# A change to a kernel

A Trainium2 kernel in raw Bass. Each change is traced through the code before it is run; then its result is given, and at the end why.

## The inputs

From the reference program:

~~~python
D_MODEL = 2048
BATCH = 1
SEQ = 512
DEPTH = 1
HEAD_DIM = D_MODEL // 16
N_HEADS_MOBA = 6
N_HEADS_FOX = 6
N_HEADS_MEM = 4
W_MOBA = N_HEADS_MOBA * HEAD_DIM
W_FOX = N_HEADS_FOX * HEAD_DIM
W_MEM = N_HEADS_MEM * HEAD_DIM
MIX_WIDTH = W_MOBA + W_FOX + W_MEM
IN_WIDTH = 4 * W_MOBA + 4 * W_FOX + N_HEADS_FOX + 2 * W_MEM
N_MEM = 256
MOBA_BLOCK = 256
MOBA_TOPK = 3
MOBA_Q_CHUNK = 16
FOX_Q_BLOCK = 128
T5_BUCKETS = 32
T5_MAX_DIST = 128
EPS = 1e-6
NEG = -1e30
kernel_name = "hybrid_moba_fox_memory_parallel_heads"
_drawn_inputs = setup_inputs
def setup_inputs(seed: int = 0) -> dict:
    key = jax.random.key(seed)
    ks = jax.random.split(key, 11)
    f32 = jnp.float32
    x = jax.random.normal(ks[0], (BATCH, SEQ, D_MODEL), f32)
    mem = jax.random.normal(ks[1], (BATCH, N_MEM, D_MODEL), f32)
    w_in = jax.random.normal(ks[2], (DEPTH, D_MODEL, IN_WIDTH), f32) * D_MODEL ** -0.5
    b_forget = 2.0 + 0.5 * jax.random.normal(ks[3], (DEPTH, N_HEADS_FOX), f32)
    w_mem_kv = jax.random.normal(ks[4], (DEPTH, D_MODEL, 2 * W_MEM), f32) * D_MODEL ** -0.5
    w_out = jax.random.normal(ks[5], (DEPTH, MIX_WIDTH, D_MODEL), f32) * MIX_WIDTH ** -0.5
    g_pre = 1.0 + 0.1 * jax.random.normal(ks[6], (DEPTH, D_MODEL), f32)
    g_post = 1.0 + 0.1 * jax.random.normal(ks[7], (DEPTH, D_MODEL), f32)
    g_mem = 1.0 + 0.1 * jax.random.normal(ks[8], (DEPTH, D_MODEL), f32)
    rel_bias = 0.5 * jax.random.normal(ks[9], (N_HEADS_MOBA, T5_BUCKETS), f32)
    return {"x": x, "mem": mem, "w_in": w_in, "b_forget": b_forget, "w_mem_kv": w_mem_kv,
            "w_out": w_out, "g_pre": g_pre, "g_post": g_post, "g_mem": g_mem,
            "rel_bias": rel_bias}
def setup_inputs(seed=0):
    import zlib
    import numpy as np
    out = dict(_drawn_inputs(seed))
    spreads = {}
    factors = {'g_mem': 2.897}
    for name, (base, spread) in spreads.items():
        noise = np.random.default_rng([zlib.crc32(name.encode()), seed]).standard_normal(out[name].shape)
        drawn = base * np.exp(spread * noise) if base else spread * noise
        out[name] = jnp.asarray(drawn.astype(out[name].dtype))
    for name, factor in factors.items():
        out[name] = (out[name] * factor).astype(out[name].dtype)
    return out
~~~

## The kernel

This version passes the check below. Parts that the changes do not touch are left out, as marked.

~~~python
import math
from contextlib import ExitStack
import numpy as np
import concourse.bass as bass
from concourse import mybir
F32 = mybir.dt.float32
F32R = mybir.dt.float32r
BF16 = mybir.dt.bfloat16
ALU = mybir.AluOpType
ACTF = mybir.ActivationFunctionType
AX_X = mybir.AxisListType.X
P = 128
D = 2048
S = 512
KT = D // P
QB = S // P
NMEM = 256
MB = NMEM // P
DH = 128
NA, NB, NM = 6, 6, 4
NAB = NA + NB
NH = NAB + NM
WG = NA * DH
# ... lines 24 to 27 left out
BUCKETS, MAX_DIST = 32, 128
TABLE = 640
COL_F = 8 * WG
COL_QM = COL_F + NB
COL_GM = COL_QM + NM * DH
RING = 4
PIECE_KT = KT // 2
PW = PIECE_KT * P
STRIPS_MEM = 2 * NM
STRIPS = STRIPS_MEM + 2 * NM + 4 * NAB
PIECES = 2 * STRIPS
# ... lines 39 to 46 stand in the diff
    n = np.maximum(dist, 1).astype(np.float32)
    large = exact + (np.log(n / exact) / math.log(MAX_DIST / exact) * (BUCKETS - exact)).astype(np.int32)
    b = np.where(dist < exact, np.maximum(dist, 0), np.minimum(large, BUCKETS - 1))
    return ((b[None, :] == np.arange(BUCKETS)[:, None]) & (dist >= 0)[None, :]).astype(np.float32)
class MHead:
    def __init__(self, m):
        self.m, self.hh, self.scores, self.pt, self.y_tile = m, m, 2 * m, 2 * m, NAB + m
        self.memory, self.v = True, m
        self.strip_q = STRIPS_MEM + 2 * m
        self.strip_g = self.strip_q + 1
# ... lines 57 to 60 left out
        self.strip_q = STRIPS_MEM + 2 * NM + 4 * a
        self.strip_k, self.strip_v, self.strip_g = self.strip_q + 1, self.strip_q + 2, self.strip_q + 3
def build(nc, x, mem, w_in, b_forget, w_mem_kv, w_out, g_pre, g_post, g_mem, rel_bias, onehot, out):
    ctx = ExitStack()
    with ctx:
        base = [(nc.sbuf_base + 31) // 32 * 32]
        def place(name, shape, dt, at=None):
            off = base[0] if at is None else at
            t = nc.alloc_sbuf_tensor_at(name, shape, dt, offset=off)
            if at is None:
                base[0] = off + (4 * int(np.prod(shape[1:])) + 31) // 32 * 32
            return t, off
        xT, _ = place("xT", [P, 2, KT, S], F32R)
        y, y_at = place("y", [P, 2, NH, S], F32R)
        raw, _ = place("raw", [P, RING, PW], F32)
        ring, ring_at = place("ring", [P, RING, 2, PW], F32R)
        q, ws_at = place("q", [P, 2, S], F32R)
        prob, _ = place("prob", [P, 2, S], F32)
        kv, _ = place("kv", [P, 4 * S], F32R)
        pT, _ = place("pT", [P, 2, QB, S], F32R)
        bias, _ = place("bias", [P, S], F32)
        ybuf, ybuf_at = place("ybuf", [P, S], F32)
        gate, _ = place("gate", [P, S], F32)
        vT, _ = place("vT", [P, S], F32)
# ... lines 85 to 90 stand in the diff
        sq, _ = place("sq", [P, 8], F32)
        part, _ = place("part", [P, QB], F32)
        stat, _ = place("stat", [P, 6, 8], F32)
        negmax, _ = place("negmax", [P, QB], F32)
        rowmax, _ = place("rowmax", [P, QB], F32)
        rowsum, _ = place("rowsum", [P, QB], F32)
        rinv, _ = place("rinv", [P, QB], F32)
        pace, _ = place("pace", [P, QB], F32)
# ... lines 99 to 106 stand in the diff
        xres, _ = place("xres", [P, 2, D], F32, at=ws_at + 4 * D)
        waste_o, _ = place("waste_o", [P, QB, S], F32, at=ws_at + 3 * 4 * D)
        memT = y[:, 1, :, :].rearrange("p k (a t) -> p (k a) t", a=2).rearrange("p (h k) t -> p h k t", h=2)
        kmv = y[:, 0, 0:8, :].rearrange("p k (a t) -> p (k a) t", a=2)
        wout_split = xT[:, :, :, :].rearrange("p h k s -> p (h k s)").rearrange(
# ... lines 112 to 115 left out
        strip_ps = [pb("strip_ps0"), pb("strip_ps1")]
        score_ps = [pb("score_ps0"), pb("score_ps1")]
        pt_ps = [pb("pt_ps0"), pb("pt_ps1")]
# ... lines 119 to 124 stand in the diff
        def sem(name):
# ... lines 126 to 132 stand in the diff
        toep_stored = sem("toep_stored")
        negc_stored = sem("negc_stored")
        gpost_landed = sem("gpost_landed")
        xres_landed = [sem("xres_landed0"), sem("xres_landed1")]
        out_stored = sem("out_stored")
        pool_consts = sem("pool_consts")
        consts_ready = sem("consts_ready")
        hi_done = sem("hi_done")
        lo_done = sem("lo_done")
        piece_used = sem("piece_used")
# ... lines 143 to 145 left out
        root_done = sem("root_done")
        stat_step = sem("stat_step")
        tile_scaled = sem("tile_scaled")
# ... lines 149 to 154 stand in the diff
        wf_hi = sem("wf_hi")
        wf_ready = sem("wf_ready")
        f_done = sem("f_done")
        f_low = sem("f_low")
        f_z = sem("f_z")
        f_neg = sem("f_neg")
# ... lines 161 to 163 left out
        f_pool = sem("f_pool")
# ... lines 165 to 188 left out
        o_gained = sem("o_gained")
        ssq_done = sem("ssq_done")
        final_done = sem("final_done")
        block = ctx.enter_context(nc.Block())
        w_in_v = w_in[0].rearrange("(k p) n -> p k n", p=P)
        w_kv_v = w_mem_kv[0].rearrange("(k p) n -> p k n", p=P)
        w_out_v = w_out[0].rearrange("(e p) n -> p e n", p=P)
        def token_tile(t):
            return mem[0, P * t:P * (t + 1), :] if t < MB else x[0, P * (t - MB):P * (t - MB + 1), :]
        def out_e0(p):
# ... lines 199 to 211 stand in the diff
                for half in range(2):
# ... lines 213 to 232 stand in the diff
                for j in range(4):
                    if j == 3:
                        row = a * P if isinstance(a, int) else sp.snap(a * P)
                        if not isinstance(a, int) or a > 0:
                            sp.wait_ge(negmax_ready, head.scores)
# ... lines 238 to 241 left out
                        sp.dma_start(bias[:], src).then_inc(bias_landed, 16)
                    load_strip(head.strip_q + j, j % 2, w_in_v, col + WG * j)
            sp.wait_ge(toep_stored, 16)
            with sp.Fori(0, NA) as a:
                load_head(a, False)
            sp.wait_ge(f_scan, 1)
            sp.dma_start(negc_dram, fbuf[:, 1, :]).then_inc(negc_stored, 16)
            sp.wait_ge(negc_stored, 16)
# ... lines 250 to 256 left out
            sp.wait_ge(y_ready, NH)
            sp.dma_start(gpost[:], g_post.partition_broadcast(P)[:, 0, :]).then_inc(gpost_landed, 16)
            for s in range(2):
                sp.dma_start(xres[:, s], x[0, P * s:P * (s + 1), :]).then_inc(xres_landed[s], 16)
# ... lines 261 to 273 stand in the diff
                pe.matmul(dst, lhs[0], rhs[0], start=start, stop=False, skip_group_check=True)
                pe.matmul(dst, lhs[1], rhs[0], start=False, stop=False, skip_group_check=True)
                return pe.matmul(dst, lhs[0], rhs[1], start=False, stop=stop, skip_group_check=True)
            def strip(t, par, rhs, n):
# ... lines 278 to 284 stand in the diff
                        last = three(strip_ps[par][:, 0:n], (w[:, 0, k], w[:, 1, k]), (rhs[:, 0, kt], rhs[:, 1, kt]),
# ... lines 286 to 293 stand in the diff
                        kt = 4 * b + j
                        last = pe.transpose(tile_ps[b][:, P * j:P * (j + 1)], stage[:, t % 3, P * kt:P * (kt + 1)],
                                            ident[:])
                    last.then_inc(tile_turned, 1)
            def turn_v(head_v, strip_v, blocks):
                pe.wait_ge(strip_free, strip_v + 1)
                if not isinstance(head_v, int) or head_v > 0:
                    pe.wait_ge(v_ready, head_v)
                for b in range(blocks):
                    last = pe.transpose(vt_ps[:, P * b:P * (b + 1)], vT[:, P * b:P * (b + 1)], ident[:])
                last.then_inc(v_turned, 1)
            def scores(head, blocks):
                pe.wait_ge(strip_free, (head.strip_q if head.memory else head.strip_k) + 1)
                for qb in blocks:
                    qs = (q[:, 0, P * qb:P * (qb + 1)], q[:, 1, P * qb:P * (qb + 1)])
                    if head.memory:
                        dst = score_ps[qb // 2][:, NMEM * (qb % 2):NMEM * (qb % 2 + 1)]
# ... lines 311 to 313 left out
                    else:
                        n = P * (qb + 1)
                        dst = score_ps[qb % 2]
# ... lines 317 to 339 left out
            def prob_times_v(head):
# ... lines 341 to 347 left out
                for hl_v, hl_p in ((0, 0), (1, 0), (0, 1)):
                    for kb in range(nb):
# ... lines 350 to 352 left out
                        else:
                            v = kv[:, S * (2 + hl_v) + P * kb:S * (2 + hl_v) + P * (kb + 1)]
                        last = pe.matmul(o_ps[:, first:S], v, pT[:, hl_p, kb, first:S],
# ... lines 356 to 379 stand in the diff
                for h in range(2):
                    last = pe.matmul(o_ps[:], wf[:, 64 * kt:64 * kt + P], xT[:, h, kt], start=kt + h == 0,
                                     stop=kt == KT - 1 and h == 1, skip_group_check=True)
            last.then_inc(f_done, 1)
            turn_v(NM - 1, STRIPS_MEM - 1, MB)
# ... lines 385 to 393 left out
            def head_strips(a, last_head):
# ... lines 395 to 404 left out
                turn_v(head.v, head.strip_v, QB)
            head_strips(0, MHead(NM - 1))
            with pe.Fori(1, NAB) as a:
# ... lines 408 to 418 stand in the diff
                        last.then_inc(o_done, 1)
                return last
            last_head = ABHead(NAB - 1)
            pe.wait_ge(strip_free, STRIPS)
            pe.wait_ge(y_ready, NH - 1)
            for p in range(OPC):
                if p == OPC - 1:
                    pe.wait_ge(y_ready, NH)
# ... lines 427 to 433 stand in the diff
                    last = out_piece(c, p, (2, 3), score_ps)
                    if p < OPC - 1:
                        last.then_inc(out_used, 1)
            out_second_pair(0)
            with pe.Fori(1, OCH - 1) as c:
                pe.wait_ge(o_copied, QB * c - 2)
                for p in range(OPC):
                    out_piece(c, p, (0, 1), strip_ps)
                pe.wait_ge(o_copied, QB * c)
                out_second_pair(c)
            c = OCH - 1
            pe.wait_ge(o_copied, QB * c - 2)
            for p in range(OPC):
                out_piece(c, p, (0, 1), strip_ps)
            pe.wait_ge(o_copied, QB * c)
            for s in (2, 3):
                for p in range(OPC):
                    out_piece(c, p, (s,), (score_ps[s - 2],))
        def strip_piece(t, par, rnd, half):
# ... lines 453 to 459 stand in the diff
            first = NM + NM + 2 * head.a
            return (head.strip_q + j + 1, (j + 1) % 2, first + (j + 1) // 2)
        def turned(bank, g, memory):
            if memory:
                return [(slice(0, S), slice(0, MB), slice(2 * P * g, 2 * P * (g + 1)))]
# ... lines 465 to 473 left out
        LATER = [(0, 1), (1, 2)]
        @block.scalar
        def _(act):
            def hi(piece, *gates):
                n, slot, rnd, dst = piece
                act.wait_ge(raw_landed[slot], 16 * (rnd + 1))
                for s_, v_ in gates:
                    act.wait_ge(s_, v_)
                act.activation(dst[:, 0], raw[:, slot], ACTF.Copy).then_inc(hi_done, 1)
            def hi_strip(ref, half):
                t = ref[0]
                piece = strip_piece(*ref, half)
                if isinstance(t, int) and t < 2:
                    hi(piece)
                else:
# ... lines 489 to 495 stand in the diff
                    hi(out_split(c, p), (o_done, QB * c))
            def load_tile(t):
                act.dma_start(stage[:, t % 3], token_tile(t)).then_inc(stage_landed[t % 3], 16)
            def squares(t):
                act.wait_ge(stage_landed[t % 3], 16 * (t // 3 + 1))
                if t:
                    act.wait_ge(squares_done, t)
                act.activation(waste[:], stage[:, t % 3], ACTF.Square, accum_out=sq[:, t:t + 1]
                               ).then_inc(squares_done, 1)
            def root(count, col):
                act.wait_ge(root_asked, count)
                act.activation(stat[:, 1, col:col + 1], stat[:, 0, col:col + 1], ACTF.Sqrt).then_inc(root_done, 1)
            def hi_tile(t):
                for b in range(4):
                    act.wait_ge(tile_turned, 4 * t + b + 1)
                    act.activation(tile_dest(t, b, 0), four(tile_ps[b]), ACTF.Copy).then_inc(tile_hi, 1)
                if t + 3 < TILES:
                    load_tile(t + 3)
            def hi_y(head):
                act.wait_ge(y_raw, head.hh + 1)
                act.activation(y[:, 0, head.y_tile], ybuf[:], ACTF.Copy).then_inc(y_hi, 1)
            def tanh_gate(head):
                act.wait_ge(piece_used, 2 * head.strip_g + 2)
                if not isinstance(head.hh, int) or head.hh > 0:
                    act.wait_ge(y_raw, head.hh)
                act.activation(gate[:], strip_ps[1][:], ACTF.Tanh, scale=0.5).then_inc(gate_tanh, 1)
            def hi_q(head):
                act.wait_ge(piece_used, 2 * head.strip_q + 2)
                act.wait_ge(scores_done, head.scores)
                act.activation(q[:, 0], strip_ps[0][:], ACTF.Copy, scale=SCALE).then_inc(q_hi, 1)
            def hi_k(head):
                act.wait_ge(piece_used, 2 * head.strip_k + 2)
                act.activation(kv[:, 0:S], strip_ps[1][:], ACTF.Copy).then_inc(k_hi, 1)
            def hi_v(count, dst, n):
                act.wait_ge(v_turned, count + 1)
                act.activation(dst, vt_ps[:, 0:n], ACTF.Copy).then_inc(v_hi, 1)
            def exps(head, i):
                act.wait_ge(negmax_ready, head.scores + i + 1)
                if head.memory:
                    if head.m > 0:
                        act.wait_ge(pt_turned, head.pt - 1 + i)
                    for qb in (2 * i, 2 * i + 1):
                        cols = slice(NMEM * (qb % 2), NMEM * (qb % 2 + 1))
# ... lines 539 to 551 left out
            def while_q(last, split):
                tanh_gate(last)
                split(0)
                if last.memory:
                    exps(last, 0)
                    exps(last, 1)
                else:
                    exps(last, 2)
                    exps(last, 3)
                    hi_pt(last, 0)
                split(1)
            def while_k(head, last, split):
                if head is not None:
                    hi_q(head)
                split(0)
                if not last.memory:
                    hi_v(last.v, kv[:, 2 * S:3 * S], S)
                one, two = LATER[not last.memory]
                hi_pt(last, one)
                split(1)
                hi_pt(last, two)
            def while_v(head, last, split):
                if head is not None:
                    hi_k(head)
                split(0)
# ... lines 577 to 614 stand in the diff
                if m >= 2:
                    hi_y(MHead(m - 2))
                if m == 0:
                    act.wait_ge(f_done, 1)
                    act.activation(fbuf[:, 1], o_ps[32:32 + NB, :], ACTF.Copy).then_inc(f_low, 1)
# ... lines 620 to 629 left out
                else:
                    act.wait_ge(f_neg, 1)
                    act.activation(fbuf[:, 1], fbuf[:, 2], ACTF.Exp).then_inc(f_exp, 1)
                hi_strip(strip_after(head, 1), 1)
            def head_strips(a, last):
# ... lines 635 to 639 left out
                while_v(head, last, lambda half: hi_strip(strip_after(head, 2), half))
                final = isinstance(a, int) and a == NAB - 1
                if not final:
                    hi_strip(strip_after(head, 3), 0)
                exps(head, 0)
# ... lines 645 to 664 stand in the diff
                copy_out(c, 1)
                for p in range(OPC):
                    hi_out(c + 1, p)
# ... lines 668 to 673 left out
        def _(dve):
            steps = [0]
            def chain(ins):
                steps[0] += 1
                ins.then_inc(stat_step, 1)
                dve.wait_ge(stat_step, steps[0])
            def minus(dst, a_, hi_):
# ... lines 681 to 693 stand in the diff
                                               in1=stat[:, 0, c], op0=ALU.mult, op1=ALU.mult))
                chain(dve.tensor_scalar(stat[:, 3, c], stat[:, 3, c], -0.5, 1.5, ALU.mult, ALU.add))
                chain(dve.tensor_tensor(stat[:, 4, c], stat[:, 2, c], stat[:, 3, c], ALU.mult))
# ... lines 697 to 705 stand in the diff
                    minus(tile_dest(t, b, 1), four(tile_ps[b]), tile_dest(t, b, 0)).then_inc(tile_taken, 1)
            def gated(head):
                dve.wait_ge(pv_done, head.hh + 1)
                dve.wait_ge(strip_free, head.strip_g + 1)
                dve.scalar_tensor_tensor(out=ybuf[:], in0=o_ps[:], scalar=0.5, in1=gate[:], op0=ALU.mult,
                                         op1=ALU.mult).then_inc(y_raw, 1)
# ... lines 712 to 714 left out
            def silu_gate(head):
                dve.wait_ge(gate_tanh, head.hh + 1)
                dve.scalar_tensor_tensor(out=gate[:], in0=gate[:], scalar=1.0, in1=strip_ps[1][:], op0=ALU.add,
                                         op1=ALU.mult).then_inc(strip_free, 1)
            def lo_q(head):
                dve.wait_ge(q_hi, head.hh + 1)
                dve.scalar_tensor_tensor(out=q[:, 1], in0=strip_ps[0][:], scalar=SCALE, in1=q[:, 0].bitcast(F32),
                                         op0=ALU.mult, op1=ALU.subtract).then_inc(strip_free, 1)
            def lo_k(head):
                dve.wait_ge(k_hi, NM + head.a + 1)
                minus(kv[:, S:2 * S], strip_ps[1][:], kv[:, 0:S]).then_inc(strip_free, 1)
            def copy_v(strip_v, count, par, n):
                dve.wait_ge(piece_used, 2 * strip_v + 2)
                dve.tensor_copy(vT[:, 0:n], strip_ps[par][:, 0:n]).then_inc(strip_free, 1)
            def lo_v(count, lo_, hi_, n):
                dve.wait_ge(v_hi, count + 1)
                minus(lo_, vt_ps[:, 0:n], hi_).then_inc(v_ready, 1)
            def row_max(head, i, forgetting=False):
                dve.wait_ge(scores_done, head.scores + i + 1)
                if head.memory:
# ... lines 735 to 738 left out
                    dve.tensor_scalar(negmax[:, two], rowmax[:, two], -1.0, None, ALU.mult).then_inc(negmax_ready, 1)
# ... lines 740 to 749 left out
            def normalise(head, pair):
# ... lines 751 to 754 left out
                for qb in (2 * pair, 2 * pair + 1):
                    if head.memory:
                        part = prob[:, pair, NMEM * (qb % 2):NMEM * (qb % 2 + 1)]
                    else:
                        part = prob[:, qb % 2, 0:P * (qb + 1)]
# ... lines 760 to 770 left out
            def while_q(last, split, forgetting=False):
                if last.memory:
                    row_max(last, 0)
                    row_max(last, 1)
                else:
                    row_max(last, 2, forgetting)
                    row_max(last, 3, forgetting)
                silu_gate(last)
                split(0)
                if last.memory:
                    normalise(last, 0)
                    normalise(last, 1)
                else:
                    normalise(last, 1)
                    lo_pt(last, 0)
                split(1)
            def while_k(head, last, split):
                if head is not None:
                    lo_q(head)
                split(0)
                if not last.memory:
                    lo_v(last.v, kv[:, 3 * S:4 * S], kv[:, 2 * S:3 * S], S)
                one, two = LATER[not last.memory]
                lo_pt(last, one)
                split(1)
                lo_pt(last, two)
            def while_v(head, last, split):
                if head is not None:
                    lo_k(head)
                gated(last)
# ... lines 801 to 816 stand in the diff
            for t in range(STRIPS_MEM):
                if 1 <= t <= NM:
                    dve.wait_ge(k_hi, t)
                    minus(kmv[:, 4 * (t - 1) + 1], strip_ps[(t - 1) % 2][:, 0:NMEM], kmv[:, 4 * (t - 1)]
                          ).then_inc(strip_free, 1)
                if t > NM:
# ... lines 823 to 843 stand in the diff
            for m in range(NM):
                head = MHead(m)
                if m >= 2:
                    gated(MHead(m - 2))
                    lo_y(MHead(m - 2))
                if m == 0:
                    dve.wait_ge(f_low, 1)
                    dve.scalar_tensor_tensor(out=fbuf[:, 0], in0=o_ps[0:NB, :], scalar=bfor[:, 0:1], in1=fbuf[:, 1],
                                             op0=ALU.add, op1=ALU.add).then_inc(f_z, 1)
# ... lines 853 to 866 left out
            def head_strips(a, last, last_forgets, forgets):
# ... lines 868 to 879 left out
                if not final:
                    lo_strip(strip_after(head, 3), 0)
# ... lines 882 to 887 stand in the diff
            with dve.Fori(1, NA) as a:
                head_strips(a, ABHead(a - 1), False, False)
            head_strips(NA, ABHead(NA - 1), False, True)
            with dve.Fori(NA + 1, NAB - 1) as a:
# ... lines 892 to 925 stand in the diff
        @block.gpsimd
# ... lines 927 to 937 stand in the diff
                ins.then_inc(f_pool, 1)
                pool.wait_ge(f_pool, steps[0])
            z, e, s2, p = fbuf[:, 0], fbuf[:, 1], fbuf[:, 2], fbuf[:, 3]
            pool.wait_ge(f_z, 1)
            chain(pool.tensor_scalar(s2, z, 0.0, 2.0, ALU.min, ALU.mult))
            pool.tensor_tensor(s2, s2, z, ALU.subtract).then_inc(f_neg, 1)
            chain(pool.tensor_scalar(z, z, 0.0, None, ALU.min))
            pool.wait_ge(f_exp, 1)
            pool.tensor_scalar(p, e, 2.0, None, ALU.add).then_inc(f_den, 1)
# ... lines 947 to 955 left out
            pool.tensor_tensor(z, p, z, ALU.subtract).then_inc(f_parts, 1)
# ... lines 957 to 972 left out
~~~

## The check

Each version is built for the chip and then run in the instruction-level simulator with its race detector on. The run must end, and the outputs must be finite and agree with the reference within bounds. A version can fail by a data race, a semaphore race, a deadlock, NaN or inf, wrong values, a read of memory that it has not written, or a refusal by the build. The simulator fills memory that was never written with NaN and refuses most reads of bytes that still belong to an earlier tile.

## Change 1, to the kernel above

~~~diff
--- before.py
+++ after.py
@@ -39,8 +39,18 @@
 OCH = D // 512
 OPC = NH // 2
 TILES = MB + QB
+SCALE_DURING = {0: 2, 2: 3, 4: 4, 5: 5}
+TURN_AFTER = {1: 2, 3: 3, 5: 4, 6: 5}
+TAKE_DURING = {2: 2, 4: 3, 6: 4, 7: 5}
+POOL_PIECES = [0, 1, 2, 3, 5, 7, 9, 11, 13, 15]
 NEWTON = 3
 SERIES = [1.0 / (2 * k + 1) for k in range(8, 0, -1)]
+OUT_SLOT = [0, 1, 4, 5, 2, 3, 6, 7]
+def lo_count(n):
+    if isinstance(n, int) and n < 2 * STRIPS_MEM:
+        pool = n in POOL_PIECES
+        return pool, sum((i in POOL_PIECES) == pool for i in range(n + 1))
+    return False, n + 1 - len(POOL_PIECES)
 def bucket_onehot():
     dist = S - 1 - np.arange(TABLE)
     exact = BUCKETS // 2
@@ -85,6 +95,7 @@
         ident, _ = place("ident", [P, P], F32)
         ident_r, _ = place("ident_r", [P, P], F32R)
         mask_r, _ = place("mask_r", [P, P], F32R)
+        ones, _ = place("ones", [1, P], F32)
         relT, _ = place("relT", [BUCKETS, NA], F32)
         bfor, _ = place("bfor", [NB, 1], F32)
         wf_raw, _ = place("wf_raw", [P, KT, NB], F32)
@@ -99,8 +110,8 @@
         stage, _ = place("stage", [P, 3, D], F32, at=ws_at)
         gain, _ = place("gain", [P, D], F32, at=ws_at + 3 * 4 * D)
         waste, _ = place("waste", [P, D], BF16, at=ybuf_at)
-        hot, _ = place("hot", [BUCKETS, TABLE], F32, at=y_at + 4 * 8 * S)
-        table, _ = place("table", [NA, TABLE], F32, at=y_at + 4 * 8 * S + 4 * TABLE)
+        hot, _ = place("hot", [BUCKETS, TABLE], F32, at=y_at + 4 * NAB * S)
+        table, _ = place("table", [NA, TABLE], F32, at=y_at + 4 * (NH * S - TABLE))
         fbuf, _ = place("fbuf", [NB, 4, S], F32, at=y_at + 4 * 8 * S)
         o_sb, _ = place("o_sb", [P, QB, D], F32, at=ring_at)
         gpost, _ = place("gpost", [P, D], F32, at=ws_at)
@@ -119,6 +130,7 @@
         o_ps = pb("o_ps")
         vt_ps = pb("vt_ps")
         tile_ps = score_ps + pt_ps
+        gain_ps = strip_ps + [o_ps, vt_ps]
         table_dram = nc.dram_tensor("table_dram", [NA, TABLE], F32).ap()
         toep_dram = nc.dram_tensor("toep_dram", [NA * P, S], F32).ap()
         negc_dram = nc.dram_tensor("negc_dram", [NB, S], F32).ap()
@@ -126,7 +138,9 @@
             return ctx.enter_context(nc.semaphore(name))
         raw_landed = [sem(f"raw_landed{i}") for i in range(RING)]
         stage_landed = [sem(f"stage_landed{i}") for i in range(3)]
-        consts_landed = sem("consts_landed")
+        rel_landed = sem("rel_landed")
+        forget_landed = sem("forget_landed")
+        gain_row_landed = sem("gain_row_landed")
         gain_landed = sem("gain_landed")
         bias_landed = sem("bias_landed")
         table_stored = sem("table_stored")
@@ -149,6 +163,9 @@
         tile_turned = sem("tile_turned")
         tile_hi = sem("tile_hi")
         tile_taken = sem("tile_taken")
+        gain_made = sem("gain_made")
+        lo_pool = sem("lo_pool")
+        part_done = sem("part_done")
         table_made = sem("table_made")
         table_copied = sem("table_copied")
         wf_cleared = sem("wf_cleared")
@@ -199,13 +216,13 @@
             return (NAB + 2 * p) % NH
         @block.sync
         def _(sp):
-            sp.dma_start(relT[:], rel_bias.rearrange("h b -> b h"), allow_slow_non_contiguous=True).then_inc(consts_landed, 16)
-            sp.dma_start(hot[:], onehot).then_inc(consts_landed, 16)
+            sp.dma_start(gain[0:1, :], g_mem).then_inc(gain_row_landed, 16)
             def load(n, slot, view, rows, col, width):
                 col = col if isinstance(col, int) else sp.snap(col)
                 src = view[:, rows, bass.ds(col, width)]
                 if not isinstance(n, int) or n >= RING:
-                    sp.wait_ge(lo_done, n - RING + 1)
+                    by_pool, count = lo_count(n - RING)
+                    sp.wait_ge(lo_pool if by_pool else lo_done, count)
                 sp.dma_start(raw[:, slot].rearrange("p (k n) -> p k n", n=src.shape[-1]), src
                              ).then_inc(raw_landed[slot], 16)
             def load_strip(t, par, view, col):
@@ -213,20 +230,24 @@
                     load(2 * t + half, 2 * par + half, view, slice(PIECE_KT * half, PIECE_KT * (half + 1)), col, P)
             for t in range(STRIPS_MEM):
                 load_strip(t, t % 2, w_kv_v, P * t)
-                if t == 0:
-                    sp.dma_start(bfor[:], b_forget.rearrange("a h -> h a"), allow_slow_non_contiguous=True).then_inc(consts_landed, 16)
-                    sp.dma_start(wf_raw[:], w_in_v[:, :, COL_F:COL_F + NB]).then_inc(consts_landed, 16)
-                if t == 2:
+                if t == 1:
+                    sp.dma_start(relT[:], rel_bias.rearrange("h b -> b h"),
+                                 allow_slow_non_contiguous=True).then_inc(rel_landed, 16)
+                    sp.dma_start(hot[:], onehot).then_inc(rel_landed, 16)
+                    sp.dma_start(bfor[:], b_forget.rearrange("a h -> h a"),
+                                 allow_slow_non_contiguous=True).then_inc(forget_landed, 16)
+                    sp.dma_start(wf_raw[:], w_in_v[:, :, COL_F:COL_F + NB]).then_inc(forget_landed, 16)
+            for m in range(NM):
+                load_strip(MHead(m).strip_q, 0, w_in_v, COL_QM + P * m)
+                load_strip(MHead(m).strip_g, 1, w_in_v, COL_GM + P * m)
+                if m == 1:
                     sp.wait_ge(table_copied, 2)
                     sp.dma_start(table_dram, table[:]).then_inc(table_stored, 16)
-                if t == 5:
+                if m == 2:
                     sp.wait_ge(table_stored, 16)
                     sp.dma_start(toep_dram.rearrange("(h p) s -> h p s", h=NA),
                                  bass.AP(table_dram.tensor, P - 1, [[TABLE, NA], [-1, P], [1, S]])
                                  ).then_inc(toep_stored, 16)
-            for m in range(NM):
-                load_strip(MHead(m).strip_q, 0, w_in_v, COL_QM + P * m)
-                load_strip(MHead(m).strip_g, 1, w_in_v, COL_GM + P * m)
             def load_head(a, forgetting):
                 head = ABHead(a)
                 col = P * a if not forgetting else 4 * WG - NA * P + P * a
@@ -261,13 +282,13 @@
             for c in range(1, OCH):
                 load_out(c)
             for s in range(QB):
-                for half in range(2):
-                    sp.wait_ge(final_done, 2 * s + half + 1)
-                    sp.dma_start(out[0, P * s:P * (s + 1), 1024 * half:1024 * (half + 1)],
-                                 o_sb[:, s, 1024 * half:1024 * (half + 1)]).then_inc(out_stored, 16)
+                for j in range(4):
+                    sp.wait_ge(final_done, 4 * s + j + 1)
+                    sp.dma_start(out[0, P * s:P * (s + 1), S * j:S * (j + 1)],
+                                 o_sb[:, s, S * j:S * (j + 1)]).then_inc(out_stored, 16)
                 if s + 2 < QB:
                     sp.dma_start(xres[:, s % 2], x[0, P * (s + 2):P * (s + 3), :]).then_inc(xres_landed[s % 2], 16)
-            sp.wait_ge(out_stored, 16 * 2 * QB)
+            sp.wait_ge(out_stored, 16 * 4 * QB)
         @block.tensor
         def _(pe):
             def three(dst, lhs, rhs, start, stop):
@@ -278,7 +299,8 @@
                 if not isinstance(t, int) or t >= 2:
                     pe.wait_ge(strip_free, t - 1)
                 for half in range(2):
-                    pe.wait_ge(lo_done, 2 * t + half + 1)
+                    by_pool, count = lo_count(2 * t + half)
+                    pe.wait_ge(lo_pool if by_pool else lo_done, count)
                     w = ring[:, 2 * par + half].rearrange("p h (k m) -> p h k m", m=P)
                     for k in range(PIECE_KT):
                         kt = PIECE_KT * half + k
@@ -286,8 +308,8 @@
                                      kt == 0, kt == KT - 1)
                     last.then_inc(piece_used, 1)
             def turn_tile(t):
-                pe.wait_ge(tile_scaled, t + 1)
                 for b in range(4):
+                    pe.wait_ge(tile_scaled, 4 * t + b + 1)
                     if t > 0:
                         pe.wait_ge(tile_taken, 4 * (t - 1) + b + 1)
                     for j in range(4):
@@ -356,24 +378,33 @@
                                          start=(hl_v, hl_p, kb) == (0, 0, 0), stop=(hl_p == 1 and kb == nb - 1),
                                          skip_group_check=True)
                 last.then_inc(pv_done, 1)
-            pe.wait_ge(consts_landed, 64)
-            pe.matmul(vt_ps[0:NA, 0:S], relT[:], hot[:, 0:S], start=True, stop=True).then_inc(table_made, 1)
-            pe.wait_ge(table_copied, 1)
-            pe.matmul(vt_ps[0:NA, 0:TABLE - S], relT[:], hot[:, S:TABLE], start=True, stop=True
-                      ).then_inc(table_made, 1)
-            pe.wait_ge(consts_ready, 1)
+            def make_table(part):
+                if part == 0:
+                    pe.wait_ge(rel_landed, 32)
+                    cols = slice(0, S)
+                else:
+                    pe.wait_ge(table_copied, 1)
+                    cols = slice(S, TABLE)
+                pe.matmul(vt_ps[0:NA, 0:cols.stop - cols.start], relT[:], hot[:, cols], start=True, stop=True
+                          ).then_inc(table_made, 1)
+            pe.wait_ge(pool_consts, 3)
+            pe.wait_ge(gain_row_landed, 16)
+            for j in range(4):
+                pe.matmul(gain_ps[j][:], ones[:], gain[0:1, S * j:S * (j + 1)], start=True, stop=True
+                          ).then_inc(gain_made, 1)
             turn_tile(0)
             turn_tile(1)
             pe.wait_ge(tile_taken, 4 * MB)
             for t in range(STRIPS_MEM):
                 strip(t, t % 2, memT, NMEM)
+                if t in (2, 3):
+                    make_table(t - 2)
                 if t == STRIPS_MEM // 2 + 1:
                     pe.wait_ge(table_copied, 2)
                 if t > STRIPS_MEM // 2:
-                    m = t - 1 - STRIPS_MEM // 2
-                    turn_v(m, t - 1, MB)
-                if t % 2:
-                    turn_tile(MB + t // 2)
+                    turn_v(t - 1 - STRIPS_MEM // 2, t - 1, MB)
+                if t in TURN_AFTER:
+                    turn_tile(TURN_AFTER[t])
             pe.wait_ge(tile_taken, 4 * TILES)
             pe.wait_ge(wf_ready, 1)
             for kt in range(KT):
@@ -408,11 +439,11 @@
                 head_strips(a, ABHead(a - 1))
             def out_piece(c, p, blocks, banks):
                 e0 = out_e0(p)
-                pe.wait_ge(lo_done, PIECES + OPC * c + p + 1)
+                pe.wait_ge(lo_done, lo_count(PIECES + OPC * c + p)[1])
                 for s, bank in zip(blocks, banks):
                     for j in range(2):
                         tok = slice(P * s, P * (s + 1))
-                        w = wout_split[:, p, :, 512 * j:512 * (j + 1)]
+                        w = wout_split[:, OUT_SLOT[p], :, S * j:S * (j + 1)]
                         last = three(bank[:], (y[:, 0, e0 + j, tok], y[:, 1, e0 + j, tok]), (w[:, 0], w[:, 1]),
                                      p == 0 and j == 0, p == OPC - 1 and j == 1)
                     if p == OPC - 1:
@@ -427,7 +458,7 @@
                 out_piece(0, p, (0, 1), strip_ps)
                 if p == 1:
                     turn_probs(last_head, (1, 2))
-                if p == 3:
+                if p == 4:
                     prob_times_v(last_head)
             def out_second_pair(c):
                 for p in range(OPC):
@@ -453,7 +484,7 @@
             slot = 2 * par + half
             return 2 * t + half, slot, rnd, ring[:, slot]
         def out_split(c, p):
-            return PIECES + OPC * c + p, p % RING, PIECES // RING + 2 * c + p // RING, wout_split[:, p]
+            return PIECES + OPC * c + p, p % RING, PIECES // RING + 2 * c + p // RING, wout_split[:, OUT_SLOT[p]]
         def strip_after(head, j):
             if head.memory:
                 return (head.strip_g, 1, NM + head.m) if j == 0 else (head.strip_g + 1, 0, NM + head.m + 1)
@@ -489,7 +520,7 @@
                     hi(piece, (piece_used, 2 * t + half - RING + 1))
             def hi_out(c, p):
                 if isinstance(c, int) and c == 0:
-                    hi(out_split(0, p), (piece_used, PIECES))
+                    hi(out_split(0, p), (piece_used, PIECES - 1 if p < OPC // 2 else PIECES))
                 elif p < OPC - 1:
                     hi(out_split(c, p), (out_used, (OPC - 1) * (c - 1) + p + 1))
                 else:
@@ -577,38 +608,37 @@
                 hi_y(last)
                 split(1)
             load_tile(0)
-            act.dma_start(gain[:], g_mem.partition_broadcast(P)[:, 0, :]).then_inc(gain_landed, 16)
             load_tile(1)
             load_tile(2)
             squares(0)
             hi_strip((0, 0, 0), 0)
             root(1, 0)
+            squares(1)
             hi_strip((0, 0, 0), 1)
-            squares(1)
             root(2, 1)
+            act.wait_ge(gain_made, 4)
+            act.dma_start(gain[:], g_pre.partition_broadcast(P)[:, 0, :]).then_inc(gain_landed, 16)
             hi_tile(0)
             hi_tile(1)
-            act.wait_ge(tile_scaled, MB)
-            act.dma_start(gain[:], g_pre.partition_broadcast(P)[:, 0, :]).then_inc(gain_landed, 16)
             for t in range(STRIPS_MEM):
                 if 1 <= t <= NM:
                     act.wait_ge(piece_used, 2 * t)
                     act.activation(kmv[:, 4 * (t - 1)], strip_ps[(t - 1) % 2][:, 0:NMEM], ACTF.Copy
                                    ).then_inc(k_hi, 1)
+                if t in TAKE_DURING:
+                    hi_tile(TAKE_DURING[t])
                 for half in range(2):
                     hi_strip((t + 1, (t + 1) % 2, (t + 1) // 2), half)
-                if t % 2 == 0:
-                    if t:
-                        hi_tile(MB + t // 2 - 1)
-                    squares(MB + t // 2)
-                    root(MB + t // 2 + 1, MB + t // 2)
+                if t in SCALE_DURING:
+                    squares(SCALE_DURING[t])
+                    root(SCALE_DURING[t] + 1, SCALE_DURING[t])
                 if t >= 6:
                     hi_v(t - 6, kmv[:, 4 * (t - 6) + 2], NMEM)
                 if t == 7:
+                    act.wait_ge(forget_landed, 32)
                     act.wait_ge(wf_cleared, 1)
                     act.activation(wf[:, 0:KT * 64].rearrange("p (k c) -> p k c", c=64)[:, :, 0:NB], wf_raw[:],
                                    ACTF.Copy).then_inc(wf_hi, 1)
-            hi_tile(TILES - 1)
             hi_v(2, kmv[:, 4 * 2 + 2], NMEM)
             for m in range(NM):
                 head = MHead(m)
@@ -645,20 +675,22 @@
                 exps(head, 1)
                 if not final:
                     hi_strip(strip_after(head, 3), 1)
+                else:
+                    hi_out(0, 0)
+                    hi_out(0, 1)
             head_strips(0, MHead(NM - 1))
             with act.Fori(1, NAB - 1) as a:
                 head_strips(a, ABHead(a - 1))
             head_strips(NAB - 1, ABHead(NAB - 2))
             last_head = ABHead(NAB - 1)
-            while_q(last_head, lambda half: hi_out(0, half))
-            while_k(None, last_head, lambda half: hi_out(0, 2 + half))
-            while_v(None, last_head, lambda half: hi_out(0, 4 + half))
-            hi_out(0, 6)
-            hi_out(0, 7)
+            while_q(last_head, lambda half: hi_out(0, 2 + half))
+            while_k(None, last_head, lambda half: hi_out(0, 4 + half))
+            while_v(None, last_head, lambda half: hi_out(0, 6 + half))
             def copy_out(c, s):
                 act.wait_ge(o_done, QB * c + s + 1)
                 bank = (strip_ps + score_ps)[s]
-                act.activation(waste_o[:, s], bank[:], ACTF.Square, accum_out=part[:, s:s + 1])
+                act.activation(waste_o[:, s], bank[:], ACTF.Square, accum_out=part[:, s:s + 1]
+                               ).then_inc(part_done, 1)
                 act.activation(o_sb[:, s, bass.ds(c * S, S)], bank[:], ACTF.Copy).then_inc(o_copied, 1)
             with act.Fori(0, OCH - 1) as c:
                 copy_out(c, 0)
@@ -681,13 +713,16 @@
                 return dve.tensor_tensor(dst, a_, hi_.bitcast(F32), ALU.subtract)
             def lo(piece):
                 n, slot, rnd, dst = piece
+                if isinstance(n, int) and lo_count(n)[0]:
+                    return
                 dve.wait_ge(hi_done, n + 1)
                 minus(dst[:, 1], raw[:, slot], dst[:, 0]).then_inc(lo_done, 1)
             def lo_strip(ref, half):
                 lo(strip_piece(*ref, half))
-            def rstd(count, col):
+            def rstd(count, col, meanwhile=lambda: None):
                 c = slice(col, col + 1)
                 dve.tensor_scalar(stat[:, 0, c], sq[:, c], 1.0 / D, EPS, ALU.mult, ALU.add).then_inc(root_asked, 1)
+                meanwhile()
                 dve.wait_ge(root_done, count)
                 chain(dve.reciprocal(stat[:, 2, c], stat[:, 1, c]))
                 chain(dve.scalar_tensor_tensor(out=stat[:, 3, c], in0=stat[:, 2, c], scalar=stat[:, 2, c],
@@ -697,9 +732,15 @@
             def scale_tile(t):
                 dve.wait_ge(squares_done, t + 1)
                 rstd(t + 1, t)
-                dve.wait_ge(gain_landed, 16 if t < MB else 32)
-                dve.scalar_tensor_tensor(out=stage[:, t % 3], in0=stage[:, t % 3], scalar=stat[:, 4, t:t + 1],
-                                         in1=gain[:], op0=ALU.mult, op1=ALU.mult).then_inc(tile_scaled, 1)
+                if t >= MB:
+                    dve.wait_ge(gain_landed, 16)
+                for j in range(4):
+                    if t == 0:
+                        dve.wait_ge(gain_made, j + 1)
+                    part_ = stage[:, t % 3, S * j:S * (j + 1)]
+                    dve.scalar_tensor_tensor(out=part_, in0=part_, scalar=stat[:, 4, t:t + 1],
+                                             in1=gain_ps[j][:] if t < MB else gain[:, S * j:S * (j + 1)],
+                                             op0=ALU.mult, op1=ALU.mult).then_inc(tile_scaled, 1)
             def lo_tile(t):
                 for b in range(4):
                     dve.wait_ge(tile_hi, 4 * t + b + 1)
@@ -801,16 +842,10 @@
                 split(0)
                 lo_y(last)
                 split(1)
-            dve.wait_ge(pool_consts, 2)
+            dve.wait_ge(pool_consts, 3)
             dve.tensor_copy(ident_r[:], ident[:])
             dve.tensor_copy(mask_r[:], vT[:, 0:P]).then_inc(consts_ready, 1)
-            dve.wait_ge(table_made, 1)
-            dve.tensor_copy(table[:, 0:S], vt_ps[0:NA, 0:S]).then_inc(table_copied, 1)
-            dve.wait_ge(table_made, 2)
-            dve.tensor_copy(table[:, S:TABLE], vt_ps[0:NA, 0:TABLE - S]).then_inc(table_copied, 1)
             scale_tile(0)
-            lo_strip((0, 0, 0), 0)
-            lo_strip((0, 0, 0), 1)
             scale_tile(1)
             lo_tile(0)
             lo_tile(1)
@@ -823,21 +858,23 @@
                     if t > NM + 1:
                         dve.wait_ge(v_turned, t - 1 - NM)
                     copy_v(t - 1, None, (t - 1) % 2, NMEM)
+                if t in TAKE_DURING:
+                    lo_tile(TAKE_DURING[t])
                 for half in range(2):
                     lo_strip((t + 1, (t + 1) % 2, (t + 1) // 2), half)
-                if t % 2 == 0:
-                    if t:
-                        lo_tile(MB + t // 2 - 1)
-                    scale_tile(MB + t // 2)
+                if t in SCALE_DURING:
+                    scale_tile(SCALE_DURING[t])
+                if t in (3, 4):
+                    cols = slice(0, S) if t == 3 else slice(S, TABLE)
+                    dve.wait_ge(table_made, t - 2)
+                    dve.tensor_copy(table[:, cols], vt_ps[0:NA, 0:cols.stop - cols.start]).then_inc(table_copied, 1)
                 if t >= 6:
                     lo_v(t - 6, kmv[:, 4 * (t - 6) + 3], kmv[:, 4 * (t - 6) + 2], NMEM)
                 if t == 7:
                     dve.memset(wf.bitcast(F32), 0.0).then_inc(wf_cleared, 1)
-                    dve.wait_ge(consts_landed, 64)
                     dve.wait_ge(wf_hi, 1)
                     wf_v = wf[:, 0:KT * 64].rearrange("p (k c) -> p k c", c=64)
                     minus(wf_v[:, :, 32:32 + NB], wf_raw[:], wf_v[:, :, 0:NB]).then_inc(wf_ready, 1)
-            lo_tile(TILES - 1)
             dve.wait_ge(v_turned, NM - 1)
             copy_v(STRIPS_MEM - 1, None, 1, NMEM)
             lo_v(2, kmv[:, 4 * 2 + 3], kmv[:, 4 * 2 + 2], NMEM)
@@ -882,6 +919,9 @@
                 normalise(head, 0)
                 if not final:
                     lo_strip(strip_after(head, 3), 1)
+                else:
+                    lo(out_split(0, 0))
+                    lo(out_split(0, 1))
             head_strips(0, MHead(NM - 1), False, False)
             dve.wait_ge(f_parts, 1)
             dve.tensor_tensor_scan(fbuf[:, 1], fbuf[:, 3], fbuf[:, 0], 0.0, ALU.add, ALU.add).then_inc(f_scan, 1)
@@ -892,34 +932,35 @@
                 head_strips(a, ABHead(a - 1), True, True)
             head_strips(NAB - 1, ABHead(NAB - 2), True, True)
             last_head = ABHead(NAB - 1)
-            while_q(last_head, lambda half: lo(out_split(0, half)), True)
-            while_k(None, last_head, lambda half: lo(out_split(0, 2 + half)))
-            while_v(None, last_head, lambda half: lo(out_split(0, 4 + half)))
-            lo(out_split(0, 6))
-            lo(out_split(0, 7))
+            while_q(last_head, lambda half: lo(out_split(0, 2 + half)), True)
+            while_k(None, last_head, lambda half: lo(out_split(0, 4 + half)))
+            while_v(None, last_head, lambda half: lo(out_split(0, 6 + half)))
+            def add_squares(c, s):
+                dve.wait_ge(part_done, QB * c + s + 1)
+                one = slice(s, s + 1)
+                return dve.tensor_tensor(sq[:, one], sq[:, one], part[:, one], ALU.add)
             def gain_out(c, s):
                 dve.wait_ge(o_copied, QB * c + s + 1)
                 o = o_sb[:, s, bass.ds(c * S, S)]
-                one = slice(s, s + 1)
-                dve.tensor_tensor(sq[:, one], sq[:, one], part[:, one], ALU.add).then_inc(ssq_done, 1)
                 dve.tensor_tensor(o, o, gpost[:, bass.ds(c * S, S)], ALU.mult).then_inc(o_gained, 1)
             chain(dve.memset(sq[:], 0.0))
             dve.wait_ge(gpost_landed, 16)
             with dve.Fori(0, OCH - 1) as c:
-                gain_out(c, 0)
-                gain_out(c, 1)
-                for p in range(OPC):
-                    lo(out_split(c + 1, p))
-                gain_out(c, 2)
-                gain_out(c, 3)
+                for s in range(QB):
+                    if s == 2:
+                        for p in range(OPC):
+                            lo(out_split(c + 1, p))
+                    add_squares(c, s).then_inc(ssq_done, 1)
+                    gain_out(c, s)
             for s in range(QB):
-                gain_out(OCH - 1, s)
-                dve.wait_ge(ssq_done, QB * (OCH - 1) + s + 1)
-                rstd(TILES + s + 1, s)
+                dve.wait_ge(ssq_done, QB * (OCH - 2) + s + 1)
+                chain(add_squares(OCH - 1, s))
+                rstd(TILES + s + 1, s, lambda: gain_out(OCH - 1, s))
                 dve.wait_ge(xres_landed[s % 2], 16 * (s // 2 + 1))
-                dve.wait_ge(o_gained, QB * (OCH - 1) + s + 1)
-                for half in range(2):
-                    cols = slice(D // 2 * half, D // 2 * (half + 1))
+                for j in range(4):
+                    if j == 3:
+                        dve.wait_ge(o_gained, QB * (OCH - 1) + s + 1)
+                    cols = slice(S * j, S * (j + 1))
                     dve.scalar_tensor_tensor(out=o_sb[:, s, cols], in0=o_sb[:, s, cols], scalar=stat[:, 4, s:s + 1],
                                              in1=xres[:, s % 2, cols], op0=ALU.mult, op1=ALU.add
                                              ).then_inc(final_done, 1)
@@ -927,11 +968,16 @@
         def _(pool):
             pool.memset(ident[:], 0.0).then_inc(f_pool, 1)
             pool.memset(vT[:, 0:P], 0.0).then_inc(f_pool, 1)
+            pool.memset(ones[:], 1.0).then_inc(pool_consts, 1)
             pool.wait_ge(f_pool, 2)
             pool.affine_select(out=ident[:], in_=ident[:], compare_op=ALU.not_equal, fill=1.0, base=0,
                                pattern=[[-1, P]], channel_multiplier=1).then_inc(pool_consts, 1)
             pool.affine_select(out=vT[:, 0:P], in_=vT[:, 0:P], compare_op=ALU.is_ge, fill=NEG, base=0,
                                pattern=[[-1, P]], channel_multiplier=1).then_inc(pool_consts, 1)
+            for n in POOL_PIECES:
+                _, slot, _, dst = strip_piece(n // 2, n // 2 % 2, n // 4, n % 2)
+                pool.wait_ge(hi_done, n + 1)
+                pool.tensor_tensor(dst[:, 1], raw[:, slot], dst[:, 0].bitcast(F32), ALU.subtract).then_inc(lo_pool, 1)
             steps = [2]
             def chain(ins):
                 steps[0] += 1
~~~

### Trace

1. The diff by hunk.
 - Constants: schedule tables, POOL_PIECES, OUT_SLOT, and `lo_count`, which splits the low-half count between `lo_pool` and `lo_done`.
 - `ones` [1,128] is added; `hot` and `table` move inside y; `gain_ps` names strip_ps0/1, o_ps, vt_ps.
 - `consts_landed` becomes `rel_landed` and `forget_landed`, with new `gain_row_landed`, `gain_made`, `lo_pool`, `part_done`.
 - SP: gain row first, constants after strip 1, table and Toeplitz stores moved to m=1 and m=2, output stored in quarters.
 - PE: broadcast matmuls for the gain, `make_table`, tile turns moved, OUT_SLOT, last P·V at p==4.
 - ACT and DVE: matching reorder, two output pieces pulled into the last head, a split final phase.
 - Pool: ones memset and ten low-half subtractions.

2. Counts of `lo_count`. Pool takes 0,1,2,3,5,7,9,11,13,15; DVE takes 4,6,8,10,12,14. Piece 4 gives lo_done 1, piece 5 gives lo_pool 5, piece 14 gives lo_done 6, piece 15 gives lo_pool 10. Piece 16 gives 17-10=7, the seventh DVE increment. SP loading n=8 waits on piece 4 (lo_done 1), and n=16 on piece 12 (lo_done 5). A loop value takes the subtracting branch, and loop pieces all lie past 15. The counts agree.

3. Can Pool write a ring slot that PE still reads? Pool waits `hi_done, n + 1`. ACT's high write of piece n>=4 waits `piece_used, 2 * t + half - RING + 1`, the earlier occupant's last use. Pool's write is therefore behind it. The raw slot is reloaded only after the low half completes, which follows the high half. The operands are all SBUF, so the PSUM ban on Pool is not touched. Each Pool subtraction is partitionwise, and its predecessors on Pool write other slots, so the unsynchronised Q7 cores do not matter here.

4. The gain broadcast. SP writes gain[0:1]; PE waits `gain_row_landed, 16` and `pool_consts, 3`, all three Pool increments, so ones and ident are written. Each [1,128] by [1,512] matmul fills one bank. DVE reads bank j after `gain_made, j + 1`; in1 is its only PSUM tensor, which the PSUM page of the Trainium skill permits. The g_pre DMA follows `gain_made, 4`, so the row has been read. Tiles t>=2 wait `gain_landed, 16`.
 Can strip(0) overwrite strip_ps0 while DVE reads it? PE waits `tile_taken, 4 * MB` = 8, and those increments follow both scale_tile calls on DVE. No overlap. Table work in vt_ps comes later still.

5. The removed `consts_ready` wait. ident_r and mask_r are written by DVE before any scaling; PE later waits on `tile_scaled` from subsequent DVE instructions. VectorE's queue is strict FIFO, so the later increments stand behind those writes. The mask source vT is next written by DVE itself.

6. Tile turns, run by hand. Turn t,b waits tile_scaled 4t+b+1 and transposes columns 512b to 512b+511, just the quarter scaled. At t=0, ACT and DVE scale tile 2; PE turns it after strip 1; both take it at t=2, whereupon ACT loads tile 5. At t=2 tile 3 is scaled, turned after strip 3, taken at t=4. Tile 4: scaled t=4, turned after 5, taken at 6. Tile 5: scaled t=5, turned after 6, taken at 7. Tile 5's stage[2] landed from the load at t=2. The strip 7 low half at DVE t=6 follows lo_tile(4), turned after strip 5, so no cycle arises.

7. Table and V in vt_ps. make_table(0) follows strip 2, and DVE copies it at t=3 after lo_strip(4), whose gate is piece_used 5 and 6, done by strip 2. make_table(1) waits `table_copied, 1`; DVE copies at t=4; PE at t=5 waits `table_copied, 2` before turn_v(0). turn_v(1) at t=6 needs v_ready 1 from DVE t=6, which needs v_turned 1, already given. The ring of waits opens.

8. Do the moved aliases collide? In y half 0, kmv holds elements 0 to 4095, fbuf 4096 to 6143, hot 6144 to 6783, table 7552 to 8191; memT is half 1. Head 0's y write at tile 12 comes after hot's last read. Table reaches tile 14, head 2's output. SP waits `table_stored, 16` at m=2 before loading head 3's strips; ACT's landing wait for those precedes the visible place where head 2's high write could fall. The definition of `wf`, memset at t=7 while table is still unsaved, is in a part left out; its overlap with either cannot be judged and no fault is claimed from it.

9. The constants. `rel_landed, 32` is the full sum of two DMAs, as is `forget_landed, 32`. ACT waits the latter before reading wf_raw; DVE reads wf_raw after wf_hi and bfor after f_low, both downstream of it.

10. Early output pieces. xT is [2,16,512]; a slot of 2 x 1024 elements is four k-tiles if slots are contiguous. Slots 0,1,4,5 are then k-tiles 0 to 7 of both halves, and 2,3,6,7 are 8 to 15. For p<4 the gate is PIECES-1 = 127, the first half of the last strip done, and the second half reads only k-tiles 8 to 15. This fits; the rest of the rearrange string is left out. Write and read both use OUT_SLOT[p].
 Deadlock? The final ACT hi_out(0,0) needs strip g's first half, whose pieces 126 and 127 were split in while_v. Pieces 128 to 131 need raw slots freed by 124 to 127. P·V at p==4 needs output piece 4's low half, in while_k's first split, ahead of the probability copies; it waits on nothing PE does later. PE's own order in the last head is left out.

11. The reuse of part. DVE reads part[:,s] after `part_done, QB * c + s + 1`. Could ACT overwrite part[:,2] for c+1 before add_squares(c,2)? ACT reaches that copy after hi_out(c+2, 4..7), whose raw loads need lo(c+2,0..3), issued on DVE after add_squares(c,2). That covers chunks up to 2 if the left-out loop tail copies 2 and 3 there. For chunk 3 the ACT tail is left out. For s=0,1, PE needs lo(c+1), which follows those adds.

12. The final phase. ssq_done 8+s+1 is add_squares(2,s); the last add is chained before rstd. For j=0,1,2 the old o_gained wait is gone: was gain_out(2,s) finished? It stands after add_squares(2,s), so ssq_done alone does not prove it. But the chain waits inside rstd await later DVE instructions on a FIFO queue, so gain_out(2,s) is behind them. j=3 waits o_gained 12+s+1, the meanwhile product. final_done 4s+j+1 matches four quarter stores, and 16*4*4 is their sum. xres reload follows final_done 4s+4.

13. Space: ones adds 512 bytes. The visible total is about 224,096 of 229,376, a margin of 5,280 before sbuf_base; the growth is small.

14. Weighing. No printed line gives a failure. The riskiest access is the early write of xT by hi_out in the last head, closed by `PIECES - 1 if p < OPC // 2 else PIECES` with OUT_SLOT. Residual risk lies in wf's place against table, and in the left-out loop tails. The forecast is that the version should pass.

Verdict before the run: it passes the check (chance of passing: 79 in 100).

### Result

The version passed the check.

## Why change 1 passed

A near version failed with a data race:

~~~text
RaceCondition: Single-core race (core 0)
READ(table_80) without proper synchronization with prior op WRITE(fbuf_81) which is Pool instruction #22, but this READ is only synchronized with Pool instructions through #20. The current op is SDMA packets on HWDGE queue of SP (qSPDynamicHW) engines 0,1,2,3,4,5 (#29 on engine 0).
Prior Instruction I-4641 :  PL TensorTensor wait:S[f_pool]>=3 out=[dt.float32@fbuf_81_set+1024:[[2048, 6], [1, 512]]] in=[dt.float32@fbuf_81_set+1024:[[2048, 6], [1, 512]], dt.float32@fbuf_81_set:[[2048, 6], [1, 512]]] op=AluOpType.subtract  update:S[f_neg]++1
[cut]
~~~

From that version to this one:

~~~diff
--- before.py
+++ after.py
@@ -111,6 +111,6 @@
         gain, _ = place("gain", [P, D], F32, at=ws_at + 3 * 4 * D)
         waste, _ = place("waste", [P, D], BF16, at=ybuf_at)
-        hot, _ = place("hot", [BUCKETS, TABLE], F32, at=y_at + 4 * 8 * S)
-        table, _ = place("table", [NA, TABLE], F32, at=y_at + 4 * 8 * S + 4 * TABLE)
+        hot, _ = place("hot", [BUCKETS, TABLE], F32, at=y_at + 4 * NAB * S)
+        table, _ = place("table", [NA, TABLE], F32, at=y_at + 4 * (NH * S - TABLE))
         fbuf, _ = place("fbuf", [NB, 4, S], F32, at=y_at + 4 * 8 * S)
         o_sb, _ = place("o_sb", [P, QB, D], F32, at=ring_at)
@@ -920,4 +920,7 @@
                 if not final:
                     lo_strip(strip_after(head, 3), 1)
+                else:
+                    lo(out_split(0, 0))
+                    lo(out_split(0, 1))
             head_strips(0, MHead(NM - 1), False, False)
             dve.wait_ge(f_parts, 1)
~~~

The easiest place to break was the table store, moved from the memory strips to SP's `if m == 1:`. By then the forget chain, started at m == 0, may already be writing `fbuf`, and no printed wait orders the store with it.

The placement keeps this right. `fbuf` takes elements 4096 to 6143 of y's first half. `at=y_at + 4 * (NH * S - TABLE)` puts `table` at 7552 to 8191, and `at=y_at + 4 * NAB * S` puts `hot` at 6144 to 6783. All are disjoint.

In the near version `table` began at 4096 + 640 and ran to 5375. `fbuf` row 2 is 5120 to 5631, so 256 elements overlapped. The message names that pair: `READ(table_80)` by an SP DMA against Pool's subtract into `fbuf_81_set+1024`, which is row 2, with `S[f_neg]++1`. The rule, from the message, is that the read must be synchronised with that write; it was only "through #20".

The kernel before change 1 kept the overlapping place, but stored the table at `t == 2` and waited for it at `t == 5`.

The near version also lacked DVE's `lo(out_split(0, 0))` and `lo(out_split(0, 1))`, so `lo_done` would stay two short and a hang is likely (inferred; the message shown reports only the race).

On a chip. No chip run of this version is shown, and a pass in the simulator leaves that open.

The trace in hindsight. Step 8 decided it: its ranges for `fbuf`, `hot` and `table` recount correctly. Step 14 instead called the early `hi_out` write the riskiest access.

Step 3 is false in "its predecessors on Pool write other slots": pieces 1, 5, 9, 13 all use slot 1 and 3, 7, 11, 15 slot 3; the immediate predecessor always differs, but earlier ones share the slot. The reuse is closed by `hi_done` and `piece_used`.

Step 7 is false in "whose gate is piece_used 5 and 6": DVE's part of strip 4 is piece 8, gate 5; piece 9 is Pool's.

The counts of steps 2, 12 and 13 hold. Steps 8, 10 and 11 left doubts on unprinted lines (`wf`, the rearrange, PE's last head, ACT's tail); the pass settles them for the simulator only.

To carry over. When a DMA store of an aliased scratch tile is moved later, compute the byte ranges of every buffer sharing that region and check whether a wait orders the store with writers that may now start before it.
